# A change to a kernel

A Trainium2 kernel in raw Bass. Each change is traced through the code before it is run; then its result is given, and at the end why.

## The inputs

From the reference program:

~~~python
D_MODEL = 1024
BATCH = 1
SEQ = 256
DEPTH = 2
D_FF = 3 * D_MODEL
FFN_CONV = 3
N_BRANCH = 3
LRU_WIDTH = D_MODEL // 2
LRU_BLOCKS = 8
LRU_BLOCK_DIM = LRU_WIDTH // LRU_BLOCKS
LRU_CONV = 4
LRU_C = 8.0
DIFF_HEADS = 4
DIFF_HEAD_DIM = D_MODEL // 16
DIFF_WIDTH = DIFF_HEADS * 2 * DIFF_HEAD_DIM
ROT_DIM = DIFF_HEAD_DIM // 4
ROPE_THETA = 500000.0
Q_BLOCK = 128
RWKV_HEAD_DIM = 64
RWKV_WIDTH = D_MODEL // 2
RWKV_HEADS = RWKV_WIDTH // RWKV_HEAD_DIM
DECAY_LORA = 64
AAA_LORA = 64
GATE_LORA = 128
MV_LORA = 32
RWKV_COLS = 3 * RWKV_WIDTH + DECAY_LORA + AAA_LORA + GATE_LORA
NORM_EPS = 1e-6
SUBLN_EPS = 1e-5
GN_EPS = 64e-5
O_LX = N_BRANCH * D_MODEL
O_LY = O_LX + LRU_WIDTH
O_Q = O_LY + LRU_WIDTH
O_K = O_Q + DIFF_WIDTH
O_V = O_K + DIFF_WIDTH
O_RW = O_V + DIFF_WIDTH
IN_COLS = O_RW + RWKV_COLS
kernel_name = "hybrid_rglru_diffattn_rwkv7_adaln_block"
~~~

The reference program's inputs, by name, type and shape:

~~~text
x: float32 [1, 256, 1024]
c: float32 [1, 1024]
positions: int32 [1, 256]
w_mod: float32 [2, 1024, 6144]
b_mod: float32 [2, 6144]
norm1_g: float32 [2, 1024]
norm2_g: float32 [2, 1024]
final_g: float32 [1024]
w_in: float32 [2, 1024, 7424]
w_merge_a: float32 [2, 512, 1024]
w_merge_b: float32 [2, 512, 1024]
w_merge_c: float32 [2, 512, 1024]
w_out: float32 [2, 1024, 1024]
lru_conv_w: float32 [2, 4, 512]
lru_conv_b: float32 [2, 512]
lru_wa: float32 [2, 8, 64, 64]
lru_ba: float32 [2, 8, 64]
lru_wx: float32 [2, 8, 64, 64]
lru_bx: float32 [2, 8, 64]
lru_lambda: float32 [2, 512]
diff_lq1: float32 [2, 64]
diff_lk1: float32 [2, 64]
diff_lq2: float32 [2, 64]
diff_lk2: float32 [2, 64]
diff_subln_g: float32 [2, 128]
rwkv_mu: float32 [2, 1792]
rwkv_w0: float32 [2, 512]
rwkv_w2: float32 [2, 64, 512]
rwkv_a0: float32 [2, 512]
rwkv_a2: float32 [2, 64, 512]
rwkv_g2: float32 [2, 128, 512]
rwkv_kk: float32 [2, 512]
rwkv_ka: float32 [2, 512]
rwkv_rk: float32 [2, 8, 64]
rwkv_lnx_g: float32 [2, 512]
rwkv_lnx_b: float32 [2, 512]
rwkv_v0: float32 [1, 512]
rwkv_v1: float32 [1, 1024, 32]
rwkv_v2: float32 [1, 32, 512]
rwkv_vmu: float32 [1, 32]
ffn_up: float32 [2, 1024, 6144]
ffn_conv_w: float32 [2, 3, 6144]
ffn_conv_b: float32 [2, 6144]
ffn_down: float32 [2, 3072, 1024]
~~~

## The kernel

This version passes the check below. Parts that the changes do not touch are left out, as marked.

~~~python
import math
from contextlib import ExitStack
import numpy as np
import concourse.bass as bass
from concourse import mybir
ALU = mybir.AluOpType
ACT = mybir.ActivationFunctionType
F32 = mybir.dt.float32
I32 = mybir.dt.int32
AX_X = mybir.AxisListType.X
P = 128
D = 1024
S = 256
L = 2
KT = D // P
W = 512
WT = W // P
FT = 3 * D // P
CH = 64
NCH = S // CH
RW, LR, AT, GA, MG, OU, UP, DN, PAIRS = 0, 7, 11, 17, 29, 35, 39, 63, 75
SLOTS = 4
PAIR = 2048
_NAMES = [("n1g", 8), ("n2g", 8), ("bmod", 48), ("mu", 14), ("w0", 4), ("a0", 4), ("v0", 4), ("ba", 4), ("bx", 4),
          ("kk", 4), ("ka", 4), ("rk", 4), ("lng", 4), ("lnb", 4), ("vmu", 1), ("sub", 1), ("cw", 16), ("cb", 4),
          ("lam", 4), ("fw", 144), ("fb", 48), ("fg", 8), ("cc", 8)]
COL, NP = {}, 0
# ... lines 28 to 31 left out
NMAT = 13
NEG0 = NMAT * P
RESET = NEG0 + 256
FREQ = RESET + 256
NC_ = FREQ + 1
WL, WG, WA, WX = 0, 512, 1024, 1536
SQ2PI = 2.0 * math.pi
MAGIC = 1.5 * 2.0 ** 23
# ... lines 40 to 42 left out
PI_IN = 3.1415925
EM05 = math.exp(-0.5)
def lambda_init(l):
    return 0.8 - 0.6 * math.exp(-0.3 * l)
def banks_of(g):
    l, k = divmod(g, PAIRS)
    if MG <= k < OU:
        return [(2 * (k - MG)) % 4, (2 * (k - MG) + 1) % 4]
    return [g % 4]
def _emptied():
    count, out = [0] * 4, []
    for g in range(L * PAIRS):
        out.append(list(count))
        if not DN <= g % PAIRS < PAIRS - 4:
            for b in banks_of(g):
                count[b] += 1
    return out
EMPTIED = _emptied()
FILL = [16] * 4 + [8] * 14
FILLED = np.cumsum(FILL) // 16
SCORES = [(0, 0, 0, 4), (0, 1, 0, 4), (1, 0, 0, 2), (1, 1, 0, 2), (1, 0, 2, 2), (1, 1, 2, 2)]
SCORE_BANK = [6, 7, 4, 5, 6, 7]
LEVELS = [M_U2, M_U4, M_U8, M_U16, M_U32]
def solve_steps():
    steps = [("ak", 0, 0, 4), ("ak", 1, 0, 5), ("n", 0, 0, 6), ("n", 1, 0, 7), ("nt", 0, 0, 4), ("nt", 1, 0, 5)]
    other = 6
    for v in range(len(LEVELS)):
        for kind in ("m", "x", "xt"):
            if kind == "xt" and v == len(LEVELS) - 1:
                continue
            for par in (0, 1):
                steps.append((kind, par, v, other + par))
            other = 10 - other
    return steps
STEPS = solve_steps()
NSTEP = len(STEPS)
def step_no(kind, par, v):
    return next(i for i, s in enumerate(STEPS) if s[:3] == (kind, par, v))
def trunk_kernel(nc, wmain, wmod, small, v1v2, params, consts, lqk, x_t, positions, y_t):
    ctx = ExitStack()
    with ctx:
        def sb(name, shape, dt=F32):
            return ctx.enter_context(nc.sbuf_tensor(name, shape, dt))
        def sem(name):
            return ctx.enter_context(nc.semaphore(name))
        X = sb("X", [P, KT, S])
        H = sb("H", [P, KT, S])
        ring = sb("ring", [P, SLOTS, PAIR])
        mring = sb("mring", [P, 2, D])
        macc = sb("macc", [P, D])
        C = sb("C", [P, NC_])
        PR = sb("PR", [P, L, NP])
        PH = sb("PH", [P, L, 20])
        SW = sb("SW", [P, 2048])
        COS = sb("COS", [P, S])
        SIN = sb("SIN", [P, S])
        G = sb("G", [P, FT, S])
        ZS = sb("ZS", [P, 12, S])
        AB = sb("AB", [P, WT, S])
        KK = sb("KK", [P, WT, S])
        GG = sb("GG", [P, WT, S])
        BON = sb("BON", [P, WT, S])
        E = sb("E", [P, WT, S])
        WY = sb("WY", [P, 2, W])
        TK = sb("TK", [P, 16, S])
        R = sb("R", [P, 24, S])
        YA = sb("YA", [P, WT, S])
        YB = sb("YB", [P, WT, S])
        RT = sb("RT", [P, S])
        mod = sb("mod", [P, 12, KT])
        Acol = sb("Acol", [P, KT])
        ones = sb("ones", [P, P])
# ... lines 115 to 117 left out
        MIDS, GF, MX, LSUM = 24, 40, 52, 60
        FH = 68
        ps = ctx.enter_context(nc.psum_tensor("ps", [P, 8, 512], F32))
        K_, R_, V_ = ZS[:, 0:4, :], ZS[:, 4:8, :], ZS[:, 8:12, :]
        LD, CUM = G[:, 14:18, :], G[:, 18:22, :]
        V1 = G[:, 22, :].rearrange("p (k m) -> p k m", k=KT)
        V2 = YB[:, 0:2, :].rearrange("p a b -> p (a b)")
        ZX, XC, LRA, LRI = TK[:, 0:4, :], TK[:, 4:8, :], TK[:, 8:12, :], TK[:, 12:16, :]
        QK, VR = R[:, 0:8, :], R[:, 8:12, :]
        VF = R[:, 0:4, :]
        AVT = R[:, 12:16, :].rearrange("p a b -> p (a b)").rearrange("p (t w) -> p t w", t=2)
        S0 = R[:, 16:20, :].rearrange("p a b -> p (a b)").rearrange("p (c h k) -> p c h k", c=2, h=4)
        S1 = TK[:, 8:16, :].rearrange("p (c h) k -> p c h k", c=2)
        PT = R[:, 0:8, :].rearrange("p (t h) q -> p t h q", t=2)
        def tok(i):
            return TK[:, 4 * i:4 * i + 4, :].rearrange("p a b -> p (a b)").rearrange("p (t w) -> p t w", t=2)
        AT_, BT_, KT_, VT_ = tok(0), tok(1), tok(2), tok(3)
        def mats(a, b):
            return R[:, a:b, :].rearrange("p a b -> p (a b)").rearrange("p (g j s) -> p g j s", j=4, s=P)
# ... lines 137 to 140 left out
        GM = [ge[:, 0], ge[:, 1], ga[:, 0]]
        ST = ga[:, 1]
        UB = TK[:, 0:4, :].rearrange("p (u t) s -> p u t s", u=2)
        def mat(i):
            return C[:, i * P:(i + 1) * P]
        def col(l, name, i=0, n=1):
            return PR[:, l, COL[name] + i:COL[name] + i + n]
        def flat(ap):
            return ap.rearrange("p a b -> p (a b)")
        def over(ap, n):
            return ap.unsqueeze(1).broadcast_to([ap.shape[0], n, ap.shape[1]])
        def along(ap, n):
            return ap.unsqueeze(2).broadcast_to([ap.shape[0], ap.shape[1], n])
        def quad(b):
            return ps[:, b, :].rearrange("p (j s) -> p j s", j=4)
        def duo(b):
            return ps[:, b, :].rearrange("p (t s) -> p t s", t=2)
        s_w = [sem(f"pair_landed{i}") for i in range(SLOTS)]
# ... lines 159 to 161 left out
        pair_done = sem("pair_done")
# ... lines 163 to 165 left out
        mod_used, mod_mm, mod_ready = sem("mod_block_used"), sem("mod_summed"), sem("mod_ready")
        x_sq, x_ss, x_rt = sem("x_squared"), sem("x_summed"), sem("x_rooted")
        h_pre, h_ready = sem("h_scaled"), sem("h_ready")
# ... lines 169 to 197 left out
        ga_up = sem("gates_ready")
        mg_ready = sem("merged_ready")
        cv_step = sem("first_taps_done")
        u_begun, cv_done, gl_done, g_ready = sem("conv_begun"), sem("conv_done"), sem("gelu_done"), sem("hidden_ready")
        n_step, n_astep = [0], [0]
        def tick(n):
            n[0] += 1
            return 1
        block = ctx.enter_context(nc.Block())
        @block.sync
        def _(sp):
            sp.dma_start(C[:, :], consts).then_inc(s_par, 16)
            sp.dma_start(PR[:, :, :], params).then_inc(s_par, 16)
            sp.dma_start(E[:, 0:2, :].rearrange("p a b -> p (a b)"), lqk.partition_broadcast(P)).then_inc(s_par, 16)
            sp.dma_start(YA[:, 0, :].bitcast(I32), positions.partition_broadcast(P)).then_inc(s_par, 16)
            sp.dma_start(X[:, :, :], x_t).then_inc(s_par, 16)
            def pair(g, ahead=True):
                if g >= SLOTS:
                    sp.wait_ge(pair_done, g - SLOTS + 1)
                sp.dma_start(ring[:, g % SLOTS, :], wmain[g]).then_inc(s_w[g % SLOTS], 16)
            for l in range(L):
                for g in range(PAIRS * l, PAIRS * l + 4):
                    pair(g)
                if l:
                    sp.wait_ge(lr_mm, 4 * l)
                else:
                    sp.wait_ge(bd_zero, 1)
                sp.dma_start(SW[:, WL:WL + 1024], small[l, :, 0:1024]).then_inc(s_sw, 16)
                for i in range(2):
                    for par in range(2):
                        at = WA + W * i
                        sp.dma_start(SW[64 * par:64 * par + 64, at:at + W].rearrange("p (j m) -> p j m", j=4)
                                     [:, :, 64 * par:64 * par + 64],
                                     small[l, 64 * par:64 * par + 64, 1024 + 256 * i:1280 + 256 * i]
                                     .rearrange("p (j m) -> p j m", j=4)).then_inc(s_sw, 16)
                if l:
                    sp.wait_ge(pair_done, PAIRS * l)
                    sp.dma_start(V1, v1v2[:, 0:256].rearrange("p (k m) -> p k m", k=KT)).then_inc(s_v12, 16)
                    sp.dma_start(V2[0:32, :], v1v2[0:32, 256:768]).then_inc(s_v12, 16)
                for k in range(4, UP):
                    pair(PAIRS * l + k)
                with sp.Fori(0, (PAIRS - UP) // 4) as i:
                    for q in range(4):
                        g0 = PAIRS * l + UP + q
                        sp.wait_ge(pair_done, i * 4 + (g0 - SLOTS + 1))
                        sp.dma_start(ring[:, g0 % SLOTS, :], wmain[i * 4 + g0]).then_inc(s_w[g0 % SLOTS], 16)
            sp.wait_ge(h_pre, 8 * 5)
            sp.dma_start(y_t, H[:, :, :]).then_inc(s_out, 16)
            sp.wait_ge(s_out, 16)
        @block.gpsimd
        def _(pool):
            pool.memset(SW[:, WA:WA + 2 * W], 0.0).then_inc(bd_zero, 1)
            pool.memset(sm[:, ONE1:ONE1 + 1], 1.0).then_inc(bd_zero, 1)
            pool.memset(sm[:, EPS6:EPS6 + 1], 1e-6).then_inc(bd_zero, 1)
            pool.memset(sm[:, EPS5:EPS5 + 1], 1e-5).then_inc(bd_zero, 1)
            pool.memset(sm[:, EPSG:EPSG + 1], 64e-5).then_inc(bd_zero, 1)
            pool.memset(ones[:, :], 1.0).then_inc(bd_zero, 1)
            def mod_blocks(a, b):
                for n in range(a, b):
                    if n >= 2:
                        pool.wait_ge(mod_used, n - 1)
                    pool.dma_start(mring[:, n % 2, :], wmod[n]).then_inc(s_m[n % 2], 16)
            mod_blocks(0, 16)
            for l in range(L):
                if l == 0:
                    mod_blocks(16, 26)
                for tt in range(2):
                    base = NSTEP * (2 * l + tt)
                    for par in range(2):
                        pool.wait_ge(t_ev, base + step_no("n", par, 0) + 1)
                        if tt:
                            pool.wait_ge(t_mm, base + step_no("n", par, 0) + 1)
                        pool.tensor_tensor(Tm[:, par], Nm[:, par], over(mat(M_L1), 4), ALU.mult).then_inc(t_init, 1)
                        pool.wait_ge(t_init, 6 * (2 * l + tt) + 3 * par + 1)
                        pool.tensor_tensor(Tm[:, par], Tm[:, par], over(mat(IDENT), 4), ALU.add).then_inc(t_init, 1)
                        pool.wait_ge(t_ev, base + step_no("nt", par, 0) + 1)
                        pool.tensor_tensor(TTm[:, 2 * tt + par], TTm[:, 2 * tt + par], over(mat(IDENT), 4),
                                           ALU.add).then_inc(t_init, 1)
                pool.wait_ge(zy_ev, 4 * (l + 1))
                pool.wait_ge(yb_ready, 2 * (l + 1))
                for c in range(3):
                    gf = sm[:, GF:GF + 12].rearrange("p (j c) -> p j c", c=3)[:, :, c]
                    pool.tensor_tensor(GM[c], along(gf, P), over(mat(BLOCKS), 4), ALU.mult).then_inc(gm_ready, 1)
                if l == 0:
                    mod_blocks(26, 32)
                for n in range(8):
                    m = 2 * (n % 4)
                    br = 1 + n // 4
                    if l == 0 and n == 4:
                        mod_blocks(32, 42)
                    g = PAIRS * l + MG + 2 + n // 2
                    b = banks_of(g)[n % 2]
                    pool.wait_ge(bank_free[b], EMPTIED[g][b] + 1)
                    if n >= 4:
                        pool.wait_ge(mg_ready, 8 * l + n - 3)
                    pool.tensor_tensor(H[:, m:m + 2, :], H[:, m:m + 2, :], G[:, 8 * br + m:8 * br + m + 2, :],
                                       ALU.add).then_inc(mg_ready, 1)
                if l == 0:
                    mod_blocks(42, 96)
        @block.scalar
        def _(act):
            A = nc.scalar.activation
# ... lines 300 to 310 left out
            def squares(n):
                for m in range(KT):
                    if n:
                        g = PAIRS * ((n - 1) // 2) + (OU if n % 2 else PAIRS - 4) + m // 2
                        act.wait_ge(bank_free[g % 4], EMPTIED[g][g % 4] + 1)
                    if m == 0 and n:
                        act.wait_ge(pair_done, PAIRS * ((n - 1) // 2) + (OU + 4 if n % 2 else PAIRS))
                    A(H[:, m, :], X[:, m, :], ACT.Square).then_inc(x_sq, 1)
                act.wait_ge(x_ss, n + 1)
                A(RT[:, :], ps[:, 4, 0:S], ACT.Sqrt, bias=sm[:, EPS6:EPS6 + 1], scale=1.0 / D).then_inc(x_rt, 1)
            def shifts(n, u):
                for m in range(KT):
                    act.wait_ge(h_pre, 8 * n + m + 1)
                    if m == 0:
                        act.wait_ge(mod_ready, u + 1)
                    A(H[:, m, :], H[:, m, :], ACT.Identity, bias=mod[:, u, m:m + 1]).then_inc(h_ready, 1)
            def evac(l, k, out, func=ACT.Identity, scale=1.0):
                g = PAIRS * l + k
                act.wait_ge(pair_done, g + 1)
                return A(out, duo(g % 4), func, scale=scale).then_inc(bank_free[g % 4], 1)
            for l in range(L):
                squares(2 * l)
# ... lines 333 to 396 left out
                def gates(point):
                    done = int(FILLED[point]) if point < len(FILL) else 12
                    while gates_out[0] < done:
                        k = GA + gates_out[0]
                        g = PAIRS * l + k
                        act.wait_ge(pair_done, g + 1)
                        if k == GA:
                            act.wait_ge(feat, 4 * (l + 1))
                        A(G[:, 2 * (k - GA):2 * (k - GA) + 2, :], duo(g % 4), ACT.Tanh, scale=0.5).then_inc(bank_free[g % 4], 1)
                        gates_out[0] += 1
# ... lines 407 to 445 left out
                for n in range(4):
# ... lines 447 to 449 left out
                    else:
                        A(WY[:, n - 2, :], ps[:, 4 + n, :], ACT.Copy).then_inc(zy_ev, 1)
                gates(99)
                for tt in range(2):
                    act.wait_ge(o_mm, 2 * l + tt + 1)
                    A(AB[:, :, tt * P:(tt + 1) * P], quad(6 + tt), ACT.Copy).then_inc(o_ev, 1)
                act.wait_ge(gn_c, 2 * l + 2)
                A(E[:, :, :], AB[:, :, :], ACT.Square).then_inc(gn_sq, 1)
                for b in range(2):
                    act.wait_ge(gn_mm, 4 * l + 3 + b)
                    A(E[:, 2 * b:2 * b + 2, :], duo(6 + b), ACT.Sqrt, scale=1.0 / 64, bias=sm[:, EPSG:EPSG + 1]).then_inc(gn_rt, 1)
                squares(2 * l + 1)
                shifts(2 * l + 1, 3 if l == 0 else 9)
                g0 = PAIRS * l + UP
                def begin(i, q, first=False):
                    b = (g0 + q) % 4
                    act.wait_ge(pair_done, i * 4 + (g0 + q + 1))
                    if not (first and q < 2):
                        act.wait_ge(g_ready, i * 4 + (FT * l + q - 1))
                    for t in range(2):
                        j = i * 4 + (q + FT * t)
                        A(UB[:, q % 2, t, :], duo(b)[:, t, :], ACT.Identity, scale=PR[:, l, bass.ds(j + (COL["fw"] + 96), 1)],
                          bias=PR[:, l, bass.ds(j + COL["fb"], 1)]).then_inc(u_begun, 1)
                def gelu(i, q):
                    act.wait_ge(cv_done, i * 4 + (FT * l + q + 1))
                    A(UB[:, q % 2, 0, :], UB[:, q % 2, 0, :], ACT.Gelu_apprx_tanh).then_inc(gl_done, 1)
                for q in range(4):
                    begin(0, q, True)
                    if q:
                        gelu(0, q - 1)
                with act.Fori(1, FT // 4) as i:
                    for q in range(4):
                        begin(i, q)
                        gelu(i, q - 1)
                gelu(0, FT - 1)
            squares(4)
        @block.vector
        def _(dve):
            V = nc.vector
            def after():
                dve.wait_ge(step, n_step[0])
# ... lines 491 to 545 left out
            def mod_loop_block(i, kt):
                dve.wait_ge(s_m[kt % 2], i * 64 + (16 * (20 + kt // 2) + 16))
                if kt == 0:
                    dve.wait_ge(mod_mm, i + 5)
                    V.tensor_scalar(macc[:, :], mring[:, 0, :], sm[:, CSIL:CSIL + 1], None, ALU.mult).then_inc(mod_used, 1)
                else:
                    dve.wait_ge(mod_used, i * 8 + (40 + kt))
                    V.scalar_tensor_tensor(macc[:, :], mring[:, kt % 2, :], sm[:, CSIL + kt:CSIL + kt + 1], macc[:, :],
                                           ALU.mult, ALU.add).then_inc(mod_used, 1)
            def mod_block(n):
                u, kt = divmod(n, 8)
                dve.wait_ge(s_m[n % 2], 16 * (n // 2 + 1))
                if kt == 0:
                    if u:
                        dve.wait_ge(mod_mm, u)
                    V.tensor_scalar(macc[:, :], mring[:, n % 2, :], sm[:, CSIL:CSIL + 1], None, ALU.mult).then_inc(mod_used, 1)
                else:
                    dve.wait_ge(mod_used, n)
                    V.scalar_tensor_tensor(macc[:, :], mring[:, n % 2, :], sm[:, CSIL + kt:CSIL + kt + 1], macc[:, :],
                                           ALU.mult, ALU.add).then_inc(mod_used, 1)
            def mod_vector(u):
                dve.wait_ge(mod_mm, u + 1)
                lay = 0 if u < 6 else 1
                V.tensor_tensor(mod[:, u, :], ps[:, 7, 0:8], col(lay, "bmod", 8 * (u % 6), 8), ALU.add).then_inc(mod_ready, 1)
            def mod_unit(u):
                for kt in range(8):
                    mod_block(8 * u + kt)
                mod_vector(u)
            mod_unit(0)
            mod_unit(1)
            def norm(n, gain, u):
                if u is None:
                    A_ = gain
                else:
                    dve.wait_ge(mod_ready, u + 1)
                    V.scalar_tensor_tensor(Acol[:, :], mod[:, u, :], 1.0, gain, ALU.add, ALU.mult).then_inc(step, tick(n_step))
                    A_ = Acol
                dve.wait_ge(x_rt, n + 1)
                V.reciprocal(RT[:, :], RT[:, :]).then_inc(step, tick(n_step))
                after()
                for m in range(KT):
                    V.scalar_tensor_tensor(H[:, m, :], X[:, m, :], A_[:, m:m + 1], RT[:, :], ALU.mult, ALU.mult).then_inc(h_pre, 1)
            def shift(src, dst, n, l, mu, out=None):
                V.tensor_tensor(dst[:, :, 1:S], src[:, :, 0:S - 1], src[:, :, 1:S], ALU.subtract).then_inc(step, tick(n_step))
                V.tensor_scalar(dst[:, :, 0:1], src[:, :, 0:1], -1.0, None, ALU.mult).then_inc(step, tick(n_step))
                after()
                for j in range(n):
                    i = V.scalar_tensor_tensor(dst[:, j, :], dst[:, j, :], col(l, "mu", mu + j), src[:, j, :], ALU.mult, ALU.add)
                    if out is None:
                        i.then_inc(step, tick(n_step))
                    else:
                        i.then_inc(out, 1)
            for l in range(L):
                norm(2 * l, col(l, "n1g", 0, 8), 0 if l == 0 else 6)
                mod_unit(2 if l == 0 else 11)
                dve.wait_ge(bank_free[(PAIRS * l) % 4], EMPTIED[PAIRS * l][(PAIRS * l) % 4] + 1)
                shift(G[:, 0:2, :], YA[:, 0:2, :], 2, l, 0, lora_z)
                for k in (1, 2):
# ... lines 604 to 607 left out
                for j in range(4):
                    V.tensor_scalar(KK[:, j, :], K_[:, j, :], col(l, "kk", j), None, ALU.mult).then_inc(kk_raw, 1)
                if l:
                    V.tensor_copy(VF, V_).then_inc(vf_moved, 1)
# ... lines 612 to 771 left out
                for tt in range(2):
                    base = NSTEP * (2 * l + tt)
                    for n, (kind, par, v, b) in enumerate(STEPS):
# ... lines 775 to 783 left out
                        elif kind == "x":
                            T_ = TTm[:, 2 * tt + par]
                            V.tensor_tensor(T_, T_, quad(b), ALU.add).then_inc(t_ev, 1)
                        else:
                            T_ = Tm[:, par]
# ... lines 789 to 808 left out
                def gated(p):
                    br, half = p // 2, p % 2
                    g = PAIRS * l + MG + p
                    dve.wait_ge(pair_done, g + 1)
                    for i, b in enumerate(banks_of(g)):
                        m = 4 * half + 2 * i
                        gate = G[:, 8 * br + m:8 * br + m + 2, :]
                        dst = H[:, m:m + 2, :] if br == 0 else gate
                        V.scalar_tensor_tensor(dst, gate, 1.0, duo(b), ALU.add, ALU.mult).then_inc(bank_free[b], 1)
# ... lines 818 to 844 left out
                dve.wait_ge(mod_ready, u + 1)
                V.tensor_scalar(sm[:, FH:FH + 8], mod[:, u, :], 0.5, None, ALU.mult).then_inc(step, tick(n_step))
                after()
                def residuals(g0, scale):
                    for g in range(g0, g0 + 4):
                        dve.wait_ge(pair_done, g + 1)
                        for i in range(2):
                            m = 2 * (g - g0) + i
                            ins = V.scalar_tensor_tensor(X[:, m, :], duo(g % 4)[:, i, :], scale[:, m:m + 1], X[:, m, :],
                                                         ALU.mult, ALU.add)
                        ins.then_inc(bank_free[g % 4], 1)
                residuals(PAIRS * l + OU, sm[:, FH:FH + 8])
                norm(2 * l + 1, col(l, "n2g", 0, 8), 4 if l == 0 else 10)
                g0 = PAIRS * l + UP
                def conv_read(i, q):
                    if q < 0:
                        return i + EMPTIED[g0 + q + 4][(g0 + q) % 4]
                    return i + (EMPTIED[g0 + q][(g0 + q) % 4] + 1)
                def taps(i, q):
                    b = (g0 + q) % 4
                    for d in (1, 2):
                        for t in range(2):
                            j = i * 4 + (q + FT * t)
                            dve.wait_ge(u_begun if d == 1 else cv_step, i * 8 + (2 * (FT * l + q) + (2 if d == 1 else 1 + t)))
                            ins = V.scalar_tensor_tensor(UB[:, q % 2, t, d:S], duo(b)[:, t, 0:S - d],
                                                         PR[:, l, bass.ds(j + (COL["fw"] + 48 * (2 - d)), 1)], UB[:, q % 2, t, d:S],
                                                         ALU.mult, ALU.add)
                            ins.then_inc(cv_step if d == 1 else (cv_done, bank_free[b])[t], 1)
                def product(i, q):
                    dve.wait_ge(gl_done, i * 4 + (FT * l + q + 1))
                    dve.wait_ge(bank_free[(g0 + q) % 4], conv_read(i, q))
                    V.tensor_tensor(G[:, bass.ds(i * 4 + q, 1), :], UB[:, q % 2, 0:1, :], UB[:, q % 2, 1:2, :], ALU.mult).then_inc(g_ready, 1)
                def up_tile(i, q, first=False):
                    taps(i, q)
                    if not (first and q == 0):
                        product(i, q - 1)
                if l == 0:
                    for q in range(8):
                        up_tile(0, q, True)
                        if q < 4:
                            mod_block(40 + 2 * q)
                            mod_block(41 + 2 * q)
                    mod_vector(5)
                    with dve.Fori(1, 3) as i:
                        for q in range(8):
                            up_tile(i * 2, q)
                            if q < 4:
                                mod_loop_block(i, 2 * q)
                                mod_loop_block(i, 2 * q + 1)
                        dve.wait_ge(mod_mm, i + 6)
                        V.tensor_tensor(mod[:, bass.ds(i + 5, 1), :], ps[:, 7, 0:8].unsqueeze(1),
                                        PR[:, 1, bass.ds(i * 8 + (COL["bmod"] - 8), 8)].unsqueeze(1), ALU.add).then_inc(mod_ready, 1)
                    product(0, FT - 1)
                    for u in range(8, 11):
                        mod_unit(u)
                else:
                    for q in range(4):
                        up_tile(0, q, True)
                    with dve.Fori(1, FT // 4) as i:
                        for q in range(4):
                            up_tile(i, q)
                    product(0, FT - 1)
                u = 5 if l == 0 else 11
                dve.wait_ge(mod_ready, u + 1)
                g1 = PAIRS * l + PAIRS - 4
                residuals(g1, mod[:, u, :])
            norm(4, col(0, "fg", 0, 8), None)
        @block.tensor
        def _(pe):
            MM = nc.tensor.matmul
            def mod_sum(u):
                pe.wait_ge(mod_used, 8 * (u + 1))
                if u:
                    pe.wait_ge(mod_ready, u)
                for j in range(KT):
                    i = MM(ps[:, 7, j:j + 1], macc[:, j * P:(j + 1) * P], sm[:, ONE1:ONE1 + 1], start=True, stop=True)
                i.then_inc(mod_mm, 1)
            def ones_sum(n):
                for m in range(KT):
                    pe.wait_ge(x_sq, 8 * n + m + 1)
                    i = MM(ps[:, 4, 0:S], ones[:, :], H[:, m, :], start=(m == 0), stop=(m == KT - 1))
                i.then_inc(x_ss, 1)
            def landed(g):
                pe.wait_ge(s_w[g % 4], 16 * (g // 4 + 1))
            def emptied(g, b):
                if EMPTIED[g][b]:
                    pe.wait_ge(bank_free[b], EMPTIED[g][b])
            def w_of(g, m, k, n=KT):
                return ring[:, g % 4, (m * n + k) * P:(m * n + k + 1) * P]
            def product(l, k, rhs, wait_h=None):
                g = PAIRS * l + k
                landed(g)
                emptied(g, g % 4)
                for m in range(2):
                    for i in range(KT):
                        if wait_h is not None and m == 0:
                            pe.wait_ge(h_ready, wait_h + i + 1)
                        last = MM(ps[:, g % 4, m * S:(m + 1) * S], w_of(g, m, i), rhs[:, i, :], start=(i == 0), stop=(i == KT - 1))
                last.then_inc(pair_done, 1)
            pe.wait_ge(s_par, 80)
            pe.wait_ge(bd_zero, 6)
            mod_sum(0)
            mod_sum(1)
            for l in range(L):
                ones_sum(2 * l)
                product(l, 0, H, wait_h=16 * l)
                mod_sum(2 if l == 0 else 11)
                for k in range(1, 4):
                    product(l, k, H)
                pe.wait_ge(s_sw, 80 * (l + 1))
                pe.wait_ge(lora_t, 3 * l + 3)
                pe.wait_ge(x_rt, 2 * l + 1)
                pe.wait_ge(mod_ready, 3 if l == 0 else 12)
                for i in range(2):
                    rows = slice(64 * i, 64 * i + 64)
                    for j in range(4):
# ... lines 961 to 1040 left out
                def scores(n):
                    t, c, h0, nh = SCORES[n]
                    rows = slice(64 * c, 64 * c + 64)
                    nk = P * (t + 1)
                    for i in range(nh):
                        h = h0 + i
                        last = MM(ps[:, SCORE_BANK[n], i * nk:(i + 1) * nk], QK[rows, h, t * P:(t + 1) * P], QK[rows, 4 + h, 0:nk],
                                  start=True, stop=True)
                    last.then_inc(sc_mm, 1)
# ... lines 1050 to 1166 left out
                def read_part(tt, m, tokm, first):
                    for j in range(4):
                        for p2 in range(2):
                            h = 2 * j + p2
                            last = MM(quad(6 + tt)[64 * p2:64 * p2 + 64, j, :], tokm[:, tt, h * 64:(h + 1) * 64], m[:, 2 * tt + p2, j, :],
                                      start=(first and j == 0), stop=False, skip_group_check=True)
                    return last
# ... lines 1174 to 1202 left out
                def merge(p, y):
                    g = PAIRS * l + MG + p
                    landed(g)
                    for i, b in enumerate(banks_of(g)):
                        emptied(g, b)
                        for m in (2 * i, 2 * i + 1):
                            for k in range(4):
                                last = MM(ps[:, b, (m % 2) * S:(m % 2 + 1) * S], w_of(g, m, k, 4), y[:, k, :], start=(k == 0), stop=(k == 3))
                    last.then_inc(pair_done, 1)
# ... lines 1212 to 1233 left out
                    product(l, OU + j, H)
                ones_sum(2 * l + 1)
                g0 = PAIRS * l + UP
                def up(i, q, first=False):
                    g = g0 + q
                    b = g % 4
                    pe.wait_ge(s_w[b], i * 16 + 16 * (g // 4 + 1))
                    pe.wait_ge(bank_free[b], i + EMPTIED[g][b])
                    for m in range(2):
                        for k in range(KT):
                            if first and q == 0 and m == 0:
                                pe.wait_ge(h_ready, 8 * (2 * l + 1) + k + 1)
                            last = MM(ps[:, b, m * S:(m + 1) * S], w_of(g, m, k), H[:, k, :], start=(k == 0), stop=(k == KT - 1))
                    last.then_inc(pair_done, 1)
                for q in range(4):
                    up(0, q, True)
                if l == 0:
# ... lines 1251 to 1265 left out
                def down(i, q, first=False):
                    g = PAIRS * l + DN + q
                    b = g % 4
                    pe.wait_ge(s_w[b], i * 16 + 16 * (g // 4 + 1))
                    if first:
                        emptied(g, b)
                    for m in range(2):
                        for k in range(KT):
                            if first and q == 0 and m == 0:
                                pe.wait_ge(g_ready, FT * l + k + 1)
                            rhs = G[:, k, :] if first else G[:, bass.ds(i * 8 + k, 1), :]
                            last = MM(ps[:, b, m * S:(m + 1) * S], w_of(g, m, k), rhs, start=(first and m == 0 and k == 0), stop=False,
                                      skip_group_check=True)
                    last.then_inc(pair_done, 1)
                for q in range(4):
                    down(0, q, True)
                if l == 0:
                    mod_sum(8)
                pe.wait_ge(g_ready, FT * (l + 1))
                with pe.Fori(1, 3) as i:
                    for q in range(4):
                        down(i, q)
                    if l == 0:
                        pe.wait_ge(mod_used, i * 8 + 72)
                        pe.wait_ge(mod_ready, i + 8)
                        for j in range(KT):
                            last = MM(ps[:, 7, j:j + 1], macc[:, j * P:(j + 1) * P], sm[:, ONE1:ONE1 + 1], start=True, stop=True)
                        last.then_inc(mod_mm, 1)
            ones_sum(4)
def kernel(x, c, positions, w_mod, b_mod, norm1_g, norm2_g, final_g, w_in, w_merge_a, w_merge_b, w_merge_c, w_out,
           lru_conv_w, lru_conv_b, lru_wa, lru_ba, lru_wx, lru_bx, lru_lambda, diff_lq1, diff_lk1, diff_lq2, diff_lk2,
           diff_subln_g, rwkv_mu, rwkv_w0, rwkv_w2, rwkv_a0, rwkv_a2, rwkv_g2, rwkv_kk, rwkv_ka, rwkv_rk, rwkv_lnx_g,
# ... lines 1298 to 1301 left out
    def blocks(w):
        return w.reshape(w.shape[0] // P, P, w.shape[1] // P, P).transpose(2, 0, 1, 3)
    def pairs(b):
        return b.reshape(-1, 16, P, P).transpose(0, 2, 1, 3).reshape(-1, P, PAIR)
    def tiles(v):
        return v.reshape(-1, P).T
# ... lines 1308 to 1325 left out
        def bd(w):
            return w.reshape(4, 2, 64, 64).transpose(1, 2, 0, 3).reshape(P, 256)
# ... lines 1328 to 1343 left out
    def level(s):
        return (i // (2 * s) == j // (2 * s)) & (i // s % 2 == 0) & (j // s % 2 == 1)
# ... lines 1346 to 1364 left out
    args = [nc.dram_tensor(f"{n}_dram", a.shape, mybir.dt.from_np(a.dtype), kind="ExternalInput").ap() for n, a in arrays.items()]
    args.append(nc.dram_tensor("y_dram", (P, KT, S), F32, kind="ExternalOutput").ap())
# ... lines 1367 to 1371 left out
~~~

## The check

Each version is built for the chip and then run in the instruction-level simulator with its race detector on. The run must end, and the outputs must be finite and agree with the reference within bounds. A version can fail by a data race, a semaphore race, a deadlock, NaN or inf, wrong values, a read of memory that it has not written, or a refusal by the build. The simulator fills memory that was never written with NaN and refuses most reads of bytes that still belong to an earlier tile. The race detector takes semaphore waits and drains, with what follows from them, as order. Queue order serves between TensorE's matmuls and transposes, except in the row-tile case below; on another engine it does not order a compute instruction's write after an earlier compute instruction's read, whatever the distance. It also counts as data races, when nothing orders them, two engines on one PSUM bank and 32-partition quadrant, reads included; two matmuls from different row tiles of one tiling mode into one bank and quadrant; and two Pool instructions in which different Q7 cores both read or both write the same 16 partitions, the cores being counted from each operand's start partition. A wait on an engine's compute instruction covers its earlier compute instructions. Most reads of SBUF or PSUM bytes last written under another tensor's name are refused, padding included.

## Change 1, to the kernel above

~~~diff
--- before.py
+++ after.py
@@ -6,6 +6,7 @@
 ALU = mybir.AluOpType
 ACT = mybir.ActivationFunctionType
 F32 = mybir.dt.float32
+F32R = mybir.dt.float32r
 I32 = mybir.dt.int32
 AX_X = mybir.AxisListType.X
 P = 128
@@ -19,6 +20,7 @@
 CH = 64
 NCH = S // CH
 RW, LR, AT, GA, MG, OU, UP, DN, PAIRS = 0, 7, 11, 17, 29, 35, 39, 63, 75
+MLP = PAIRS - UP
 SLOTS = 4
 PAIR = 2048
 _NAMES = [("n1g", 8), ("n2g", 8), ("bmod", 48), ("mu", 14), ("w0", 4), ("a0", 4), ("v0", 4), ("ba", 4), ("bx", 4),
@@ -96,7 +98,11 @@
         SW = sb("SW", [P, 2048])
         COS = sb("COS", [P, S])
         SIN = sb("SIN", [P, S])
+        at_g = nc.sbuf_base
         G = sb("G", [P, FT, S])
+        at_r = nc.sbuf_base
+        R = sb("R", [P, 24, S])
+        at_k = nc.sbuf_base + WT * S * 4
         ZS = sb("ZS", [P, 12, S])
         AB = sb("AB", [P, WT, S])
         KK = sb("KK", [P, WT, S])
@@ -104,10 +110,17 @@
         BON = sb("BON", [P, WT, S])
         E = sb("E", [P, WT, S])
         WY = sb("WY", [P, 2, W])
-        TK = sb("TK", [P, 16, S])
-        R = sb("R", [P, 24, S])
+        at_y = nc.sbuf_base
         YA = sb("YA", [P, WT, S])
         YB = sb("YB", [P, WT, S])
+        at_tk = nc.sbuf_base
+        TK = sb("TK", [P, 16, S])
+        WH = nc.alloc_sbuf_tensor_at("WH", [P, 2, PAIR], F32R, offset=at_k)
+        WLO = nc.alloc_sbuf_tensor_at("WLO", [P, 2, PAIR], F32R, offset=at_k + 16 * S * 4)
+        HH = nc.alloc_sbuf_tensor_at("HH", [P, KT, S], F32R, offset=at_y)
+        HL = nc.alloc_sbuf_tensor_at("HL", [P, KT, S], F32R, offset=at_tk + 8 * S * 4)
+        GH = nc.alloc_sbuf_tensor_at("GH", [P, FT, S], F32R, offset=at_g)
+        GL = nc.alloc_sbuf_tensor_at("GL", [P, FT, S], F32R, offset=at_r)
         RT = sb("RT", [P, S])
         mod = sb("mod", [P, 12, KT])
         Acol = sb("Acol", [P, KT])
@@ -118,7 +131,7 @@
         MIDS, GF, MX, LSUM = 24, 40, 52, 60
         FH = 68
         ps = ctx.enter_context(nc.psum_tensor("ps", [P, 8, 512], F32))
-        K_, R_, V_ = ZS[:, 0:4, :], ZS[:, 4:8, :], ZS[:, 8:12, :]
+        V_, K_, R_ = ZS[:, 0:4, :], ZS[:, 4:8, :], ZS[:, 8:12, :]
         LD, CUM = G[:, 14:18, :], G[:, 18:22, :]
         V1 = G[:, 22, :].rearrange("p (k m) -> p k m", k=KT)
         V2 = YB[:, 0:2, :].rearrange("p a b -> p (a b)")
@@ -141,6 +154,7 @@
         GM = [ge[:, 0], ge[:, 1], ga[:, 0]]
         ST = ga[:, 1]
         UB = TK[:, 0:4, :].rearrange("p (u t) s -> p u t s", u=2)
+        TP = TK[:, 4:6, :]
         def mat(i):
             return C[:, i * P:(i + 1) * P]
         def col(l, name, i=0, n=1):
@@ -198,7 +212,10 @@
         ga_up = sem("gates_ready")
         mg_ready = sem("merged_ready")
         cv_step = sem("first_taps_done")
-        u_begun, cv_done, gl_done, g_ready = sem("conv_begun"), sem("conv_done"), sem("gelu_done"), sem("hidden_ready")
+        u_begun, cv_done, gl_done, g_ready = sem("conv_begun"), sem("conv_done"), sem("gelu_done"), sem("hidden_split")
+        hi_ready, lo_ready, half_done = sem("weights_high_ready"), sem("weights_low_ready"), sem("half_pair_done")
+        hh_ready, hl_ready, g_prod, gh_ready = (sem("input_high_ready"), sem("input_low_ready"), sem("hidden_multiplied"),
+                                                sem("hidden_high_ready"))
         n_step, n_astep = [0], [0]
         def tick(n):
             n[0] += 1
@@ -212,7 +229,9 @@
             sp.dma_start(YA[:, 0, :].bitcast(I32), positions.partition_broadcast(P)).then_inc(s_par, 16)
             sp.dma_start(X[:, :, :], x_t).then_inc(s_par, 16)
             def pair(g, ahead=True):
-                if g >= SLOTS:
+                if g >= PAIRS and g < PAIRS + SLOTS:
+                    sp.wait_ge(lo_ready, 2 * (g - UP - SLOTS + 1))
+                elif g >= SLOTS:
                     sp.wait_ge(pair_done, g - SLOTS + 1)
                 sp.dma_start(ring[:, g % SLOTS, :], wmain[g]).then_inc(s_w[g % SLOTS], 16)
             for l in range(L):
@@ -234,12 +253,12 @@
                     sp.wait_ge(pair_done, PAIRS * l)
                     sp.dma_start(V1, v1v2[:, 0:256].rearrange("p (k m) -> p k m", k=KT)).then_inc(s_v12, 16)
                     sp.dma_start(V2[0:32, :], v1v2[0:32, 256:768]).then_inc(s_v12, 16)
-                for k in range(4, UP):
+                for k in range(4, UP + 4):
                     pair(PAIRS * l + k)
-                with sp.Fori(0, (PAIRS - UP) // 4) as i:
+                with sp.Fori(1, (PAIRS - UP) // 4) as i:
                     for q in range(4):
                         g0 = PAIRS * l + UP + q
-                        sp.wait_ge(pair_done, i * 4 + (g0 - SLOTS + 1))
+                        sp.wait_ge(lo_ready, i * 8 + (2 * (MLP * l + q) - 6))
                         sp.dma_start(ring[:, g0 % SLOTS, :], wmain[i * 4 + g0]).then_inc(s_w[g0 % SLOTS], 16)
             sp.wait_ge(h_pre, 8 * 5)
             sp.dma_start(y_t, H[:, :, :]).then_inc(s_out, 16)
@@ -293,7 +312,9 @@
                     pool.tensor_tensor(H[:, m:m + 2, :], H[:, m:m + 2, :], G[:, 8 * br + m:8 * br + m + 2, :],
                                        ALU.add).then_inc(mg_ready, 1)
                 if l == 0:
-                    mod_blocks(42, 96)
+                    mod_blocks(42, 88)
+                else:
+                    mod_blocks(88, 96)
         @block.scalar
         def _(act):
             A = nc.scalar.activation
@@ -323,6 +344,10 @@
                     act.wait_ge(h_pre, 8 * n + m + 1)
                     if m == 0:
                         act.wait_ge(mod_ready, u + 1)
+                    if n % 2:
+                        if m == 0:
+                            act.wait_ge(pair_done, PAIRS * (n // 2) + OU)
+                        A(HH[:, m, :], H[:, m, :], ACT.Identity, bias=mod[:, u, m:m + 1]).then_inc(hh_ready, 1)
                     A(H[:, m, :], H[:, m, :], ACT.Identity, bias=mod[:, u, m:m + 1]).then_inc(h_ready, 1)
             def evac(l, k, out, func=ACT.Identity, scale=1.0):
                 g = PAIRS * l + k
@@ -458,14 +483,28 @@
                 for b in range(2):
                     act.wait_ge(gn_mm, 4 * l + 3 + b)
                     A(E[:, 2 * b:2 * b + 2, :], duo(6 + b), ACT.Sqrt, scale=1.0 / 64, bias=sm[:, EPSG:EPSG + 1]).then_inc(gn_rt, 1)
+                g0 = PAIRS * l + UP
+                def high(i, n, early=False):
+                    b = (g0 + n) % 4
+                    act.wait_ge(s_w[b], i * 16 + 16 * ((g0 + n) // 4 + 1))
+                    for h in range(2):
+                        part = slice(h * D, h * D + D)
+                        if early:
+                            act.wait_ge(pair_done, PAIRS * l + OU)
+                        elif h == 0:
+                            act.wait_ge(half_done, i * 4 + (MLP * l + n - 1))
+                        else:
+                            act.wait_ge(pair_done, i * 4 + (g0 + n - 1))
+                        A(WH[:, n % 2, part], ring[:, b, part], ACT.Copy).then_inc(hi_ready, 1)
+                high(0, 0, True)
+                high(0, 1, True)
                 squares(2 * l + 1)
                 shifts(2 * l + 1, 3 if l == 0 else 9)
-                g0 = PAIRS * l + UP
                 def begin(i, q, first=False):
                     b = (g0 + q) % 4
                     act.wait_ge(pair_done, i * 4 + (g0 + q + 1))
                     if not (first and q < 2):
-                        act.wait_ge(g_ready, i * 4 + (FT * l + q - 1))
+                        act.wait_ge(g_prod, i * 4 + (FT * l + q - 1))
                     for t in range(2):
                         j = i * 4 + (q + FT * t)
                         A(UB[:, q % 2, t, :], duo(b)[:, t, :], ACT.Identity, scale=PR[:, l, bass.ds(j + (COL["fw"] + 96), 1)],
@@ -473,15 +512,29 @@
                 def gelu(i, q):
                     act.wait_ge(cv_done, i * 4 + (FT * l + q + 1))
                     A(UB[:, q % 2, 0, :], UB[:, q % 2, 0, :], ACT.Gelu_apprx_tanh).then_inc(gl_done, 1)
+                def hidden_high(i, q):
+                    act.wait_ge(g_prod, i * 4 + (FT * l + q + 1))
+                    A(GH[:, bass.ds(i * 4 + q, 1), :], TP[:, q % 2:q % 2 + 1, :], ACT.Copy).then_inc(gh_ready, 1)
+                def act_tile(i, q, first=False):
+                    high(i, q + 2)
+                    begin(i, q, first)
+                    if not (first and q < 1):
+                        gelu(i, q - 1)
+                    if not (first and q < 2):
+                        hidden_high(i, q - 2)
                 for q in range(4):
-                    begin(0, q, True)
-                    if q:
-                        gelu(0, q - 1)
+                    act_tile(0, q, True)
                 with act.Fori(1, FT // 4) as i:
                     for q in range(4):
-                        begin(i, q)
-                        gelu(i, q - 1)
+                        act_tile(i, q)
                 gelu(0, FT - 1)
+                hidden_high(0, FT - 2)
+                hidden_high(0, FT - 1)
+                with act.Fori(FT // 4, MLP // 4 - 1) as i:
+                    for q in range(4):
+                        high(i, q + 2)
+                high(0, MLP - 2)
+                high(0, MLP - 1)
             squares(4)
         @block.vector
         def _(dve):
@@ -597,7 +650,8 @@
                         i.then_inc(out, 1)
             for l in range(L):
                 norm(2 * l, col(l, "n1g", 0, 8), 0 if l == 0 else 6)
-                mod_unit(2 if l == 0 else 11)
+                if l == 0:
+                    mod_unit(2)
                 dve.wait_ge(bank_free[(PAIRS * l) % 4], EMPTIED[PAIRS * l][(PAIRS * l) % 4] + 1)
                 shift(G[:, 0:2, :], YA[:, 0:2, :], 2, l, 0, lora_z)
                 for k in (1, 2):
@@ -853,9 +907,22 @@
                             ins = V.scalar_tensor_tensor(X[:, m, :], duo(g % 4)[:, i, :], scale[:, m:m + 1], X[:, m, :],
                                                          ALU.mult, ALU.add)
                         ins.then_inc(bank_free[g % 4], 1)
+                g0 = PAIRS * l + UP
+                def low(i, n):
+                    b = (g0 + n) % 4
+                    for h in range(2):
+                        part = slice(h * D, h * D + D)
+                        dve.wait_ge(hi_ready, i * 8 + (2 * (MLP * l + n) + h + 1))
+                        V.tensor_tensor(WLO[:, n % 2, part], ring[:, b, part], WH[:, n % 2, part].bitcast(F32),
+                                        ALU.subtract).then_inc(lo_ready, 1)
+                low(0, 0)
+                low(0, 1)
                 residuals(PAIRS * l + OU, sm[:, FH:FH + 8])
                 norm(2 * l + 1, col(l, "n2g", 0, 8), 4 if l == 0 else 10)
-                g0 = PAIRS * l + UP
+                for m in range(KT):
+                    dve.wait_ge(hh_ready, KT * l + m + 1)
+                    dve.wait_ge(h_ready, KT * (2 * l + 1) + m + 1)
+                    V.tensor_tensor(HL[:, m, :], H[:, m, :], HH[:, m, :].bitcast(F32), ALU.subtract).then_inc(hl_ready, 1)
                 def conv_read(i, q):
                     if q < 0:
                         return i + EMPTIED[g0 + q + 4][(g0 + q) % 4]
@@ -873,37 +940,55 @@
                 def product(i, q):
                     dve.wait_ge(gl_done, i * 4 + (FT * l + q + 1))
                     dve.wait_ge(bank_free[(g0 + q) % 4], conv_read(i, q))
-                    V.tensor_tensor(G[:, bass.ds(i * 4 + q, 1), :], UB[:, q % 2, 0:1, :], UB[:, q % 2, 1:2, :], ALU.mult).then_inc(g_ready, 1)
+                    V.tensor_tensor(TP[:, q % 2, :], UB[:, q % 2, 0, :], UB[:, q % 2, 1, :], ALU.mult).then_inc(g_prod, 1)
+                def hidden_low(i, q):
+                    dve.wait_ge(gh_ready, i * 4 + (FT * l + q + 1))
+                    V.tensor_tensor(GL[:, bass.ds(i * 4 + q, 1), :], TP[:, q % 2:q % 2 + 1, :],
+                                    GH[:, bass.ds(i * 4 + q, 1), :].bitcast(F32), ALU.subtract).then_inc(g_ready, 1)
                 def up_tile(i, q, first=False):
+                    low(i, q + 2)
                     taps(i, q)
-                    if not (first and q == 0):
+                    if not (first and q < 2):
+                        hidden_low(i, q - 2)
+                    if not (first and q < 1):
                         product(i, q - 1)
                 if l == 0:
+                    beside = [(0, 1), (2, 3), (4,), (5,), (6,), (7,), (), ()]
                     for q in range(8):
                         up_tile(0, q, True)
-                        if q < 4:
-                            mod_block(40 + 2 * q)
-                            mod_block(41 + 2 * q)
+                        for kt in beside[q]:
+                            mod_block(40 + kt)
                     mod_vector(5)
                     with dve.Fori(1, 3) as i:
                         for q in range(8):
                             up_tile(i * 2, q)
-                            if q < 4:
-                                mod_loop_block(i, 2 * q)
-                                mod_loop_block(i, 2 * q + 1)
+                            for kt in beside[q]:
+                                mod_loop_block(i, kt)
                         dve.wait_ge(mod_mm, i + 6)
                         V.tensor_tensor(mod[:, bass.ds(i + 5, 1), :], ps[:, 7, 0:8].unsqueeze(1),
                                         PR[:, 1, bass.ds(i * 8 + (COL["bmod"] - 8), 8)].unsqueeze(1), ALU.add).then_inc(mod_ready, 1)
-                    product(0, FT - 1)
-                    for u in range(8, 11):
-                        mod_unit(u)
                 else:
                     for q in range(4):
                         up_tile(0, q, True)
                     with dve.Fori(1, FT // 4) as i:
                         for q in range(4):
                             up_tile(i, q)
-                    product(0, FT - 1)
+                hidden_low(0, FT - 2)
+                product(0, FT - 1)
+                hidden_low(0, FT - 1)
+                for r in range(3):
+                    for q in range(4):
+                        n = FT + 4 * r + q + 2
+                        if n < MLP:
+                            low(0, n)
+                        if l == 0:
+                            if q == 0 and r:
+                                mod_vector(7 + r)
+                            mod_block(8 * (8 + r) + 2 * q)
+                            mod_block(8 * (8 + r) + 2 * q + 1)
+                        elif r < 2:
+                            mod_block(88 + 4 * r + q)
+                mod_vector(10 if l == 0 else 11)
                 u = 5 if l == 0 else 11
                 dve.wait_ge(mod_ready, u + 1)
                 g1 = PAIRS * l + PAIRS - 4
@@ -948,13 +1033,14 @@
             for l in range(L):
                 ones_sum(2 * l)
                 product(l, 0, H, wait_h=16 * l)
-                mod_sum(2 if l == 0 else 11)
+                if l == 0:
+                    mod_sum(2)
                 for k in range(1, 4):
                     product(l, k, H)
                 pe.wait_ge(s_sw, 80 * (l + 1))
                 pe.wait_ge(lora_t, 3 * l + 3)
                 pe.wait_ge(x_rt, 2 * l + 1)
-                pe.wait_ge(mod_ready, 3 if l == 0 else 12)
+                pe.wait_ge(mod_ready, 3 if l == 0 else 11)
                 for i in range(2):
                     rows = slice(64 * i, 64 * i + 64)
                     for j in range(4):
@@ -1234,17 +1320,22 @@
                     product(l, OU + j, H)
                 ones_sum(2 * l + 1)
                 g0 = PAIRS * l + UP
+                def passes(out, n, m, k, high, low, start, stop):
+                    at = slice((m * KT + k) * P, (m * KT + k + 1) * P)
+                    MM(out, WH[:, n % 2, at], high, start=start, stop=False, skip_group_check=True)
+                    MM(out, WH[:, n % 2, at], low, start=False, stop=False, skip_group_check=True)
+                    return MM(out, WLO[:, n % 2, at], high, start=False, stop=stop, skip_group_check=True)
                 def up(i, q, first=False):
                     g = g0 + q
                     b = g % 4
-                    pe.wait_ge(s_w[b], i * 16 + 16 * (g // 4 + 1))
                     pe.wait_ge(bank_free[b], i + EMPTIED[g][b])
                     for m in range(2):
+                        pe.wait_ge(lo_ready, i * 8 + (2 * (MLP * l + q) + m + 1))
                         for k in range(KT):
                             if first and q == 0 and m == 0:
-                                pe.wait_ge(h_ready, 8 * (2 * l + 1) + k + 1)
-                            last = MM(ps[:, b, m * S:(m + 1) * S], w_of(g, m, k), H[:, k, :], start=(k == 0), stop=(k == KT - 1))
-                    last.then_inc(pair_done, 1)
+                                pe.wait_ge(hl_ready, KT * l + k + 1)
+                            last = passes(ps[:, b, m * S:(m + 1) * S], q, m, k, HH[:, k, :], HL[:, k, :], k == 0, k == KT - 1)
+                        last.then_inc((half_done, pair_done)[m], 1)
                 for q in range(4):
                     up(0, q, True)
                 if l == 0:
@@ -1266,17 +1357,17 @@
                 def down(i, q, first=False):
                     g = PAIRS * l + DN + q
                     b = g % 4
-                    pe.wait_ge(s_w[b], i * 16 + 16 * (g // 4 + 1))
                     if first:
                         emptied(g, b)
                     for m in range(2):
+                        pe.wait_ge(lo_ready, i * 8 + (2 * (MLP * l + FT + q) + m + 1))
                         for k in range(KT):
                             if first and q == 0 and m == 0:
                                 pe.wait_ge(g_ready, FT * l + k + 1)
-                            rhs = G[:, k, :] if first else G[:, bass.ds(i * 8 + k, 1), :]
-                            last = MM(ps[:, b, m * S:(m + 1) * S], w_of(g, m, k), rhs, start=(first and m == 0 and k == 0), stop=False,
-                                      skip_group_check=True)
-                    last.then_inc(pair_done, 1)
+                            at = k if first else bass.ds(i * 8 + k, 1)
+                            last = passes(ps[:, b, m * S:(m + 1) * S], q, m, k, GH[:, at, :], GL[:, at, :],
+                                          first and m == 0 and k == 0, False)
+                        last.then_inc((half_done, pair_done)[m], 1)
                 for q in range(4):
                     down(0, q, True)
                 if l == 0:
@@ -1291,6 +1382,8 @@
                         for j in range(KT):
                             last = MM(ps[:, 7, j:j + 1], macc[:, j * P:(j + 1) * P], sm[:, ONE1:ONE1 + 1], start=True, stop=True)
                         last.then_inc(mod_mm, 1)
+                if l == 1:
+                    mod_sum(11)
             ones_sum(4)
 def kernel(x, c, positions, w_mod, b_mod, norm1_g, norm2_g, final_g, w_in, w_merge_a, w_merge_b, w_merge_c, w_out,
            lru_conv_w, lru_conv_b, lru_wa, lru_ba, lru_wx, lru_bx, lru_lambda, diff_lq1, diff_lk1, diff_lq2, diff_lk2,
~~~

### Trace

1. The diff, hunk by hunk:
- `F32R`, and `MLP = 36`.
- Layout: `R` now follows `G`. Overlays `WH`, `WLO`, `HH`, `HL`, `GH`, `GL` (float32r) are placed by offset.
- `V_, K_, R_` are reordered in `ZS`, and `TP = TK[:, 4:6, :]` is new.
- Semaphores `hi_ready`, `lo_ready`, `half_done`, `hh_ready`, `hl_ready`, `g_prod`, `gh_ready` are new, and `g_ready` now means the split hidden.
- SP: ring refills of MLP pairs wait on `lo_ready`.
- Pool: mod blocks are cut at 88.
- ScalarE: `shifts` writes `HH` as well; `high`, `hidden_high` and `act_tile` are new, and `begin` waits on `g_prod`.
- VectorE: `low`, `HL`, `hidden_low`, product into `TP`, mod blocks respaced, unit 11 at the end.
- TensorE: three float32r passes in `up` and `down`; `mod_sum(11)` is last; a wait falls from 12 to 11.

2. Overlay bytes. `V_` takes 4096 B of `ZS`, so `at_k` is the start of `K_`. `WH` is 2*2048*4 = 16384 B, which covers `ZS[4:12]` 8192 + `AB` 4096 + `KK` 4096. `WLO` is 16384 B and covers `GG`, `BON`, `E` and `WY`, 4096 each. `HH` takes 8192 B, `YA` and `YB`. `HL` takes `TK[8:16]`, clear of `UB` (0:4) and `TP` (4:6). `GH` and `GL` are 24576 B each, exactly `G` and `R`. The space total does not grow. `V_`, which layer 1 copies by `V.tensor_copy(VF, V_)`, stays outside `WH`. Whether omitted lines index `ZS` directly is not visible.

3. Ring refills. Pair n of the MLP replaces n-4. At i=1, q=0 in layer 0 the wait is 8+0-6 = 2, both halves of n=0. At i=8, q=3 (n=35) it is 64+6-6 = 64, so n=0..31. For g=75, `2 * (g - UP - SLOTS + 1)` = 66, so n=0..32, and pair 71 is n=32. A `lo_ready` increment follows `hi_ready`, which follows the `s_w` wait in `high`, so both ring readers and the semaphore wait are covered.

4. `WH` reuse. `high(n)` half 0 waits `half_done` >= n-1, which is pair n-2 half 0. Half 1 waits `pair_done` >= g0+n-1, which is pair g0+n-2. TensorE had waited `lo_ready` for that pair, so VectorE's read of `WH` is covered too. `low` waits `hi_ready`, so its write of `WLO` comes after the same TensorE reads. After the `act_tile` loop, n runs from 26 to 33 for i=6,7, then 34 and 35, so nothing is skipped.

5. Could the early `high(0, 0, True)` destroy `AB` or `KK` while they are in use? It waits `pair_done >= PAIRS*l + OU`, after all merges, of which the last two take inputs that derive from those buffers. Could it deadlock? Pair 39 is loaded after `pair_done` 36 and pair 40 after 37. Those need only output products, whose banks the gating emptied; `residuals` is not needed. No cycle in the printed lines.

6. Are VectorE's reads of `TP` ordered before its next write there? Take `product(5)`, writing slot 1 after `hidden_low(3)`. In tile 5 the order is `hidden_low(3)`, `product(4)`. `begin(6)` waits `g_prod` >= 5, so `product(4)` and everything earlier is complete. `taps(6)`, before `product(5)`, waits on `u_begun` from `begin(6)`. Closed. At the end, `product(23)` follows `hidden_low(22)`, whose `gh_ready` 23 came after `g_prod` 23, which covers `hidden_low(21)`. Closed.

7. Mod units. Layer 0's tail: `low(FT+6)` needs pair FT+4, which TensorE reaches after `mod_sum(8)` (`mod_used` 72, `mod_ready` 8, both given earlier). `mod_vector(8)` and (9) then find `mod_mm` 9 and 10. The last sum needs `mod_used` 88 and `mod_ready` 10. Layer 1: blocks 88..95 fill two rounds and `mod_sum(11)` waits `mod_used` 96. The wait changed to 11 fits units 0..10. TensorE's mod sum in the `up` loop is left out; its place against the slower `beside` spacing cannot be checked.

8. Matmul operands. Both sides of every pass are float32r, written as such by ScalarE or VectorE, and the VectorE reads use `.bitcast(F32)` under the same names. `start` goes only to the first of the three passes. In `down` the single start for a bank is at m=0, k=0; by the PSUM page of the Trainium skill it clears the whole bank's bits, so m=1 overwrites and then accumulates. Consistent.

9. The changed `shifts`, for n=1, m=0. ScalarE waits `h_pre` 9, `mod_ready` 4 and `pair_done` 35. Then come:
`A(HH[:, m, :], H[:, m, :], ACT.Identity, ...).then_inc(hh_ready, 1)`
`A(H[:, m, :], H[:, m, :], ACT.Identity, ...).then_inc(h_ready, 1)`
The first reads `H[:, 0, :]`; the second writes the same 256 columns. Is there a wait between them? `hh_ready` is incremented by the first, but its only printed waiter is VectorE, in the `HL` loop. ScalarE has no `wait_ge` between the two calls. The check says that on an engine other than TensorE, queue order does not order a write after an earlier read.

10. Could an indirect path order them? The waits of the first call all precede it. VectorE's `HL` step m waits both `hh_ready` and `h_ready`, so it comes after the second call and gives no return edge. The next ScalarE wait, `h_pre` 8n+m+2, is met by `norm` with no dependence on `hh_ready`. So the read and the write of `H[:, m, :]` are unordered for all eight m, in both layers. Before the change only one in-place instruction touched each slice, so this pair is new. The values might still come out right, since both stream in the same order, but the detector takes only waits and drains as order.

11. Remaining places. `GH` over `G`: `hidden_high(0)` waits `g_prod` 1, beyond the gating and the `pair_done` of the output products. V1 and V2 are loaded after `pair_done` 75, past the last readers of `GH` and `HH`. Layer 1's first writes into `YA` and `ZS` come after `pair_done` 76. No further fault in printed lines.

12. Weighing. Ring, weight-split, hidden-split and mod counts close. The uncertain points are omitted lines: direct `ZS` use and the TensorE mod sum. The fault met first is the ScalarE pair in `shifts(1, 3)`: a read of `H[:, m, :]` followed by a write of it with no wait between. It holds on every schedule, so the forecast is a data race on `H` in SBUF.

Verdict before the run: it fails with a data race (chance of passing: 12 in 100).

### Result

The version passed the check.

## Why change 1 passed

A near version read memory that it had not written, or went out of bounds:

~~~text
RuntimeError: Attempt to read data for sbuf tensor ZS (id: 19) accessed memory that's potentially conflicting with
  - WH_49 (line 118, 
~~~

From that version to this one:

~~~diff
--- before.py
+++ after.py
@@ -103,5 +103,5 @@
         at_r = nc.sbuf_base
         R = sb("R", [P, 24, S])
-        at_zs = nc.sbuf_base
+        at_k = nc.sbuf_base + WT * S * 4
         ZS = sb("ZS", [P, 12, S])
         AB = sb("AB", [P, WT, S])
@@ -110,4 +110,5 @@
         BON = sb("BON", [P, WT, S])
         E = sb("E", [P, WT, S])
+        WY = sb("WY", [P, 2, W])
         at_y = nc.sbuf_base
         YA = sb("YA", [P, WT, S])
@@ -115,7 +116,6 @@
         at_tk = nc.sbuf_base
         TK = sb("TK", [P, 16, S])
-        WY = sb("WY", [P, 2, W])
-        WH = nc.alloc_sbuf_tensor_at("WH", [P, 2, PAIR], F32R, offset=at_zs)
-        WLO = nc.alloc_sbuf_tensor_at("WLO", [P, 2, PAIR], F32R, offset=at_zs + 16 * S * 4)
+        WH = nc.alloc_sbuf_tensor_at("WH", [P, 2, PAIR], F32R, offset=at_k)
+        WLO = nc.alloc_sbuf_tensor_at("WLO", [P, 2, PAIR], F32R, offset=at_k + 16 * S * 4)
         HH = nc.alloc_sbuf_tensor_at("HH", [P, KT, S], F32R, offset=at_y)
         HL = nc.alloc_sbuf_tensor_at("HL", [P, KT, S], F32R, offset=at_tk + 8 * S * 4)
@@ -132,5 +132,5 @@
         FH = 68
         ps = ctx.enter_context(nc.psum_tensor("ps", [P, 8, 512], F32))
-        K_, R_, V_ = ZS[:, 0:4, :], ZS[:, 4:8, :], ZS[:, 8:12, :]
+        V_, K_, R_ = ZS[:, 0:4, :], ZS[:, 4:8, :], ZS[:, 8:12, :]
         LD, CUM = G[:, 14:18, :], G[:, 18:22, :]
         V1 = G[:, 22, :].rearrange("p (k m) -> p k m", k=KT)
~~~

The easiest place to break is layer 0's `V_`. Layer 1 reads it with `V.tensor_copy(VF, V_)` under `if l`, after layer 0's MLP has filled `WH` through `high`.

In the near version `WH` began at `at_zs`. Its 16384 B covered all of `ZS` (12288 B), `V_` at `ZS[:, 8:12, :]` included, and `AB`. The message refuses a read of `ZS` over bytes of `WH_49`; the reader is likely that copy.

Two lines belong together here: `V_, K_, R_ = ZS[:, 0:4, :], ZS[:, 4:8, :], ZS[:, 8:12, :]` puts `V_` in the first 4096 B, and `at_k = nc.sbuf_base + WT * S * 4` starts `WH` just past them. `WH` and `WLO` together take 32768 B: eight slices of `ZS`, then `AB`, `KK`, `GG`, `BON`, `E` and `WY`. `WY` therefore had to move ahead of `at_y`, or `WLO` would have run into `YA`.

The deciding rule comes from the check and the message: most reads of bytes last written under another tensor's name are refused. In the printed lines of the original kernel no tensor lay over `ZS`. The pass shows that no other printed overlay is read stale in this run.

The trace in hindsight. Steps 9 and 10 went wrong. They took the two `shifts` calls, `A(HH[:, m, :], H[:, m, :], ...)` and the in-place `A(H[:, m, :], H[:, m, :], ...)`, as a certain race. They are right that no printed wait lies between the calls, and the stated rule read literally supports the finding. The run reported none.

What makes the detector accept this pair is not shown; the printed code does not settle it. The error was to take a report of it as certain. The Trainium skill's page on PSUM calls ScalarE's queue strict FIFO, and both calls walk the same slice in the same order; that they are safe on a chip is likely, not run.

Step 2 did place `V_` outside `WH`, but never said that layer 0's values must live through the MLP until layer 1, which is the reason for the layout. Step 12 left it out of the weighing. The counts in steps 3, 4, 6 and 7 recount correctly.

To carry over. When scratch is laid over buffers by offset, list each value that one layer leaves for the next and add up the bytes of each overlay against it, moved neighbours included.
